# A change to a kernel

A Trainium2 kernel in raw Bass for eight cores. Each change is traced through the code before it is run; then its result is given, and at the end why.

## The inputs

From the reference program:

~~~python
D_MODEL = 1024
BATCH = 8
SEQ = 2048
DEPTH = 2
N_MIXERS = 2
GMLP_CHUNK = 128
GMLP_WIDTH = 2 * D_MODEL
GMLP_GROUPS = 8
GMLP_GROUP_DIM = GMLP_WIDTH // GMLP_GROUPS
N_HEADS = 8
HEAD_DIM = D_MODEL // N_HEADS
MOBA_BLOCK = 256
MOBA_TOPK = 3
MOBA_QCHUNK = 16
ROPE_THETA = 10000.0
D_FF = 2816
CONV_WIDTH = 3
EPS = 1e-6
NEG_INF = -1e30
N_A_LAYERS = (DEPTH + 1) // 2
N_B_LAYERS = DEPTH // 2
def setup_inputs(seed: int = 0) -> dict:
    key = jax.random.key(seed)
    ks = jax.random.split(key, 16)
    f32 = jnp.float32
    nrm = lambda k, shape, s: jax.random.normal(k, shape, f32) * s
    return {
        "x": nrm(ks[0], (BATCH, SEQ, D_MODEL), 1.0),
        "mix_norm": 1.0 + nrm(ks[1], (DEPTH, D_MODEL), 0.05),
        "a_w_in": nrm(ks[2], (N_A_LAYERS, D_MODEL, 2 * GMLP_WIDTH), D_MODEL ** -0.5),
        "a_v_gain": 1.0 + nrm(ks[3], (N_A_LAYERS, GMLP_WIDTH), 0.05),
        "a_w_s": nrm(ks[4], (N_A_LAYERS, GMLP_GROUPS, GMLP_CHUNK, GMLP_CHUNK), GMLP_CHUNK ** -0.5),
        "a_b_s": 1.0 + nrm(ks[5], (N_A_LAYERS, GMLP_GROUPS, GMLP_CHUNK), 0.1),
        "a_w_out": nrm(ks[6], (N_A_LAYERS, GMLP_WIDTH, D_MODEL), GMLP_WIDTH ** -0.5),
        "b_w_qkv": nrm(ks[7], (N_B_LAYERS, D_MODEL, 3 * D_MODEL), D_MODEL ** -0.5),
        "b_w_o": nrm(ks[8], (N_B_LAYERS, D_MODEL, D_MODEL), D_MODEL ** -0.5),
        "ffn_norm": 1.0 + nrm(ks[9], (DEPTH, D_MODEL), 0.05),
        "ffn_w_up": nrm(ks[10], (DEPTH, D_MODEL, 2 * D_FF), D_MODEL ** -0.5),
        "ffn_conv_w": nrm(ks[11], (DEPTH, CONV_WIDTH, 2 * D_FF), CONV_WIDTH ** -0.5),
        "ffn_conv_b": nrm(ks[12], (DEPTH, 2 * D_FF), 0.02),
        "ffn_w_down": nrm(ks[13], (DEPTH, D_FF, D_MODEL), D_FF ** -0.5),
        "final_norm": 1.0 + nrm(ks[14], (D_MODEL,), 0.05),
    }
~~~

## The kernel

This version passes the check below. Parts that the changes do not touch are left out, as marked.

~~~python
import numpy as np
import concourse.bass as bass
import concourse.mybir as mybir
from concourse.bass_utils import run_bass_kernel_spmd
F32 = mybir.dt.float32
BF16 = mybir.dt.bfloat16
I32 = mybir.dt.int32
AF = mybir.ActivationFunctionType
ALU = mybir.AluOpType
AX = mybir.AxisListType
D = 1024
SEQ = 2048
# ... lines 13 to 48 left out
def slab_offsets():
    offs = {}
    o = 0
    for k, n in slab_defs().items():
# ... lines 53 to 57 left out
        self.sem = nc.alloc_semaphore(name)
        self.at = {step: by * (n + 1) for n, step in enumerate(steps)}
        self.last = by * len(self.at)
NORMS = (0, 2, 1, 3, 4)
HALVES = range(2)
TILES = range(4)
CHUNKS = range(8)
HEADS = range(8)
def act_squares(g, tt, c):
    return g != 0 or tt == 0 and c % 2 == 0
SQ = [(0, tt, c) for tt in TILES for c in CHUNKS]
SQ += [(2, tt, c) for c in CHUNKS for tt in range(2)] + [(2, tt, c) for tt in (2, 3) for c in CHUNKS]
SQ += [(g, tt, c) for g in (1, 3, 4) for tt in TILES for c in CHUNKS]
SQ_SLOT = {k: n % 4 for n, k in enumerate(k for k in SQ if k[0] != 3)}
SQ_BEFORE = {k: m for m, k in zip([k for k in SQ if k[0] != 3], [k for k in SQ if k[0] != 3][4:])}
for _tt in TILES:
    for _c in CHUNKS:
        SQ_SLOT[3, _tt, _c] = _c
        if _tt:
            SQ_BEFORE[3, _tt, _c] = (3, _tt - 1, _c)
NT = [(g, tt) for g in NORMS for tt in TILES]
SUMS_BEHIND = {4: ((1, 6), (1, 7)), 5: ((0, 0), (0, 1)), 6: ((0, 2), (0, 3), (0, 4)), 7: ((0, 5),)}
def tile_by_tile(tiles):
    return [(dc, tt) for dc in range(4) for tt in tiles] + [(dc, tt) for tt in tiles for dc in range(4, 8)]
def mixed_behind(p):
    lag = 5 if p <= 6 else max(0, 5 - (p - 5) // 2)
    return p - lag
def mix_after(p):
    return range(max(0, mixed_behind(p - 1) + 1), mixed_behind(p) + 1) if p > 0 else range(max(0, mixed_behind(0) + 1))
STEPS = [(t, n) for t in TILES for n in range(2 * t + 2)]
# ... lines 88 to 94 stand in the diff
def ropes_of(h):
    return [u for u in units_of(h) if u < 8]
ROPE = {(h, u): 8 * h + n for h in range(8) for n, u in enumerate(ropes_of(h))}
ROPES = sorted(ROPE, key=ROPE.get)
def first_col(t, n):
    return 256 if n == 2 * t + 1 else 0
def masked_cols(t, n):
    if t < 2 or n > 2 * t:
        return None
    return (256, 512) if n == 2 * t else (0, 512)
def chunks_in(h, i):
    if h == 7:
        return []
    first = i + sum(STEPS[k][1] == 0 for k in range(i))
    return [first, first + 1] if STEPS[i][1] == 0 else [first]
OUT_IN_LAST = {4: (0, 0, 2), 5: (0, 2, 4), 6: (0, 4, 6), 7: (0, 6, 7), 8: (0, 7, 8),
# ... lines 111 to 137 stand in the diff
    if h == 3:
        return [("wo", 0, tt, dc) for tt in range(3) for dc in range(8)] + [("out", 3, 3)] + [("wo", 0, 3, dc) for dc in range(8)]
    last = [("wo", 1, 3, dc) for dc in range(8)]
    return [("out", 7, 3)] + last + [("stat", 2), ("stat", 3)]
def bank_users():
    order = [("unit", 0, u) for u in units_of(0)] + [("gate", 0)]
    for h in range(8):
        for i in range(NS):
            order += [("unit", h + 1, units_of(h + 1)[c // 2]) for c in chunks_in(h, i) if c % 2 == 0]
            order += extras_in(h, i)
        order += extras_behind(h)
    bank, before, last = {}, {}, {}
    b = 1
    for user in order:
        b = OTHER_UNITS.index(user[2]) % 2 if user[0] == "unit" and user[1] else 1 - b
        bank[user], before[user], last[b] = b, last.get(b), user
    return bank, before
BANK, BEFORE = bank_users()
def bank_done_before(h, i):
    t, n = STEPS[i]
    if n == 2 * t + 1:
        return h, t, 0
    if n == 0 and t > 0:
        return h, t - 1, 1
    if n == 0 and h > 0:
        return h - 1, 3, 1
    return None
def step_ahead(h, i, by):
    g = h * NS + i + by
    return (g // NS, g % NS) if g < 8 * NS else None
def slab_order():
    seq = []
    for half in HALVES:
        seq += [("Wv%d_%d" % (vb, kh), half) for vb in range(4) for kh in range(2)]
        seq += [("Wu%d" % fc, half) for fc in range(16)]
        seq += [("Wo%d" % dc, half) for dc in range(8 if half == 0 else 4)]
    def ffn(l):
        for G in range(2):
# ... lines 176 to 178 left out
    for h in HEADS:
# ... lines 180 to 185 left out
def build_nc():
# ... lines 187 to 196 left out
    def alloc(name, shape, dt, at=None):
        n = 2 if dt == BF16 else 4
        for s_ in shape[1:]:
            n *= s_
        off = sb_off[0] if at is None else at
        off = (off + 63) // 64 * 64
        assert off + n <= SB_LIMIT, (name, off, n)
        t = nc.alloc_sbuf_tensor_at(name, list(shape), dt, offset=off)
        if at is None:
            sb_off[0] = off + n
        return t
# ... lines 208 to 211 left out
    ident = alloc("ident", [128, 128], BF16)
    ones = alloc("ones", [128, 128], BF16)
    epst = alloc("epst", [128, 1], F32)
    wsb_at = (sb_off[0] + 63) // 64 * 64
# ... lines 216 to 221 left out
    kmb = alloc("kmb", [128, 8], BF16)
# ... lines 223 to 254 left out
    attnT = alloc("attnT", [128, 4, SEQ], BF16)
    qT, kT, vh = [], [], []
    set_at = sb_off[0]
    for s_ in range(2):
        qT.append(alloc("qT%d" % s_, [128, SEQ], BF16))
        kT.append(alloc("kT%d" % s_, [128, SEQ], BF16))
        vh.append(alloc("vh%d" % s_, [128, 16, 130], BF16))
# ... lines 262 to 267 left out
    assert sb_off[0] <= conv_at
    sb_off[0] = conv_at
    kf = alloc("kf", [128, 640], F32, at=conv_at)
    pT = [alloc("pT%d" % i, [128, 2, 512], BF16) for i in range(2)] + [pT2]
    r1 = alloc("r1", [128, 2, 512], F32)
    mrep3 = [alloc("mrep3_0", [128, 3, 512], BF16)]
    assert sb_off[0] <= conv_at + 11264
    sb_off[0] = conv_at + 11264 + 16384
    mrep2 = alloc("mrep2", [128, 4, 512], BF16)
    mrep3.append(alloc("mrep3_1", [128, 3, 512], BF16))
    late = cst_at + 4 * C_WS
    r2 = alloc("r2", [128, 2, 512], F32, at=late)
    an = alloc("an", [128, 2, 2, 2, 128], BF16, at=late + 4096)
    mrow = alloc("mrow", [8, 1024], BF16, at=late + 6144)
    cm = alloc("cm", [128, 128], BF16, at=wsb_at)
    mrep3d = alloc("mrep3d", [128, 256], BF16, at=wsb_at + 1024)
    gm = alloc("gm", [128, 8, 8], F32, at=small_at)
# ... lines 285 to 290 stand in the diff
    pb = [pair[0][:, 0, :], pair[0][:, 1, :], pair[1][:, 0, :], pair[1][:, 1, :]] + [p[:, :] for p in single]
    o_bank = single[0:2]
    a_bank = single[2:4]
    O_STEP = 132
    SIX = {0: (0, 1, 2, 3, 4, 5), 1: (0, 1, 2, 3, 6, 7)}
    STAT = {0: (6, 7), 2: (6, 7), 1: (4, 5), 4: (6, 7)}
    def sig(name, steps, by=1):
        return Signal(nc, name, steps, by)
    SLABS = slab_order()
    SLAB_AT = {key: i for i, key in enumerate(SLABS)}
    w_landed = [sig("w_landed%d" % s, [i for i in range(len(SLABS)) if i % SLOTS == s], 16) for s in range(SLOTS)]
    def slab(name, turn=0):
        i = SLAB_AT[(name, turn)]
        return wslots[i % SLOTS], w_landed[i % SLOTS].sem, w_landed[i % SLOTS].at[i]
    wx_landed = [sig("wx_landed%d" % i, ["Wo", 0, 1], 16) for i in range(4)]
    cst_in = [sig("cst_in%d" % i, [0], 16) for i in range(2)]
    x_in = {(tt, hf): sig("x_in%d_%d" % (tt, hf), [0], 16) for tt in TILES for hf in HALVES}
# ... lines 308 to 313 left out
    setup = sig("setup", ["ident", "ones", "eps", "msk", "half", "freq0", "sign", "wsb"])
    angle = sig("angle", SINCOS + ["signed"])
    masks_set = sig("masks_set", ["cm", "elig", "negb", "ones_v0", "ones_v1"])
# ... lines 317 to 322 left out
    y_dve = sig("y_dve", [(g, tt, c) for g, tt in NT for c in CHUNKS])
    VB = [(half, vb, ch) for half in HALVES for vb in range(4) for ch in CHUNKS]
    UT = [(half, fc, tt) for half in HALVES for fc in range(16) for tt in range(2)]
    WO_ORDER = [[(dc, tt) for dc in CHUNKS for tt in range(2)], tile_by_tile(range(2))]
    WO = [(half, dc, tt) for half in HALVES for dc, tt in WO_ORDER[half]]
    v_mm, v_gelu, v_sq = sig("v_mm", VB), sig("v_gelu", VB), sig("v_sq", VB)
    ssq_zero, ss_sum, rv_sqrt, rv_ok = (sig(n, HALVES) for n in ("ssq_zero", "ss_sum", "rv_sqrt", "rv_ok"))
    v_scaled = sig("v_scaled", [(half, ch) for half in HALVES for ch in CHUNKS])
    u_mm, u_gelu, s_mm, t1_ok, us_ok = (sig(n, UT) for n in ("u_mm", "u_gelu", "s_mm", "t1_ok", "us_ok"))
    wo_mm, wo_add = sig("wo_mm", WO), sig("wo_add", WO)
    LG = [(l, G) for l in range(2) for G in range(2)]
    UP = [(l, G, n) for l, G in LG for n in range(44)]
    DN_ORDER = [[(dc, tt) for dc in CHUNKS for tt in TILES], tile_by_tile(TILES)]
    DN = [(l, G, dc, tt) for l, G in LG for dc, tt in DN_ORDER[G]]
    pad_ok = sig("pad_ok", [(l, w) for l in range(2) for w in "gu"])
    up_mm = sig("up_mm", [(*k, w) for k in UP for w in "gu"])
    evac = sig("evac", [(*k, w) for k in UP for w in ("ag", "tg", "au", "tu")])
    tap = sig("tap", [(*k, w) for k in UP for w in ("g1", "u1", "g0", "u0")])
    gate_gelu, act_ok = sig("gate_gelu", UP), sig("act_ok", UP)
    dn_mm, dn_add = sig("dn_mm", DN), sig("dn_add", DN)
# ... lines 343 to 355 stand in the diff
    mask_out = sig("mask_out", HEADS, 16)
    mask_in2, mask_in3 = sig("mask_in2", HEADS, 32), sig("mask_in3", HEADS, 48)
    score_mm, p_exp, pv_mm = sig("score_mm", ST), sig("p_exp", ST), sig("pv_mm", ST)
    p_own = sig("p_own", [(h, i) for h, i in ST if STEPS[i][1] >= 2 * STEPS[i][0]])
    p_sel = sig("p_sel", [(h, i) for h, i in ST if masked_cols(*STEPS[i])])
    rec_ok, an_ok = sig("rec_ok", OB), sig("an_ok", OB)
    turn_mm, at_ok = sig("turn_mm", OT), sig("at_ok", OT)
    wb_mm, wb_add = sig("wb_mm", WB), sig("wb_add", WB)
    slab_done = {}
    for half in HALVES:
        for vb in range(4):
            for kh in range(2):
                slab_done["Wv%d_%d" % (vb, kh), half] = (v_mm, (half, vb, 7))
        for fc in range(16):
            slab_done["Wu%d" % fc, half] = (u_mm, (half, fc, 1))
        for dc in range(8 if half == 0 else 4):
# ... lines 372 to 377 left out
    for h in HEADS:
# ... lines 379 to 383 left out
    def wait_h(e, g, tt, c):
        if g == 0:
            e.wait_ge(x_in[tt, c // 4].sem, x_in[tt, c // 4].last)
        elif g == 2:
            e.wait_ge(wo_add.sem, wo_add.at[tt // 2, c, tt % 2])
        elif g == 3:
            e.wait_ge(wb_add.sem, wb_add.at[1, tt, c])
        else:
            e.wait_ge(dn_add.sem, dn_add.at[0 if g == 1 else 1, 1, c, tt])
    def ts(tt):
        return slice(tt * 512, (tt + 1) * 512)
    def gain(g, c):
        return cst[:, C_GAIN + g * 8 + c:C_GAIN + g * 8 + c + 1]
    def cw(l, chunk, k):
        o = C_CW + (l * 44 + chunk) * 3 + k
        return cst[:, o:o + 1]
    def cb(l, chunk):
        o = C_CB + l * 44 + chunk
# ... lines 402 to 407 stand in the diff
        for c in cs:
            if c == 0 and g == 3:
                pe_take(e, "stat", tt)
            elif c == 0 and tt >= 2:
                e.wait_ge(rs_ln.sem, rs_ln.at[g, tt - 2])
            if act_squares(g, tt, c):
                e.wait_ge(sq_act.sem, sq_act.at[g, tt, c])
            else:
                e.wait_ge(sq_dve.sem, sq_dve.at[g, tt, c])
            if (g, tt, c) == (0, 0, 0):
                e.wait_ge(setup.sem, setup.at["ones"])
            e.matmul(bank, lhsT=ones[:, :], rhs=(sqb3 if g == 3 else sqb)[:, SQ_SLOT[g, tt, c], :], start=c == 0,
                     stop=c == 7).then_inc(stat_mm.sem, 1)
    def pe_wait_y(e, g, tt, c):
        e.wait_ge(y_dve.sem, y_dve.at[g, tt, c])
    def pe_gmlp_v(e, half):
        for vb in range(4):
            wv = []
            for kh in range(2):
                wt, landed, value = slab("Wv%d_%d" % (vb, kh), half)
                wv.append(wt[:, :].rearrange("p (k c) -> p k c", k=4))
                if vb > 0 or half > 0:
                    e.wait_ge(landed, value)
            for ch in CHUNKS:
# ... lines 432 to 441 left out
                elif half > 0:
                    e.wait_ge(wo_add.sem, wo_add.at[(0, *WO_ORDER[0][(12, 13, 14, 15, 10, 11)[i]])])
                for k in CHUNKS:
# ... lines 445 to 447 left out
                    if vb == 0 and ch % 4 == 0:
                        pe_wait_y(e, 0, t0 // 512, k)
                    mm = e.matmul(pb[i % 6], lhsT=yT[:, k, t0:t0 + 128], rhs=wv[k // 4][:, k % 4, :], start=k == 0, stop=k == 7)
                mm.then_inc(v_mm.sem, 1)
    def pe_gmlp_u(e, half, p):
        fc, tt = p // 2, p % 2
# ... lines 454 to 461 left out
        for k in CHUNKS:
            mm = e.matmul(pb[p % 4], lhsT=wu[:, k, :], rhs=yT[:, k, ts(half * 2 + tt)], start=k == 0, stop=k == 7)
        mm.then_inc(u_mm.sem, 1)
    def pe_gmlp_mix(e, half, q):
        fc, tt = q // 2, q % 2
        if q >= 4:
            e.wait_ge(t1_ok.sem, t1_ok.at[half, (q - 4) // 2, q % 2])
        elif q < 2:
# ... lines 470 to 475 left out
        for c4 in range(4):
            mm = e.matmul(pb[4 + q % 4][:, c4 * 128:(c4 + 1) * 128], lhsT=vtm[:, tt * 4 + c4, fc * 128:(fc + 1) * 128],
                          rhs=wsb[:, fc // 2, :], start=True, stop=True)
        mm.then_inc(s_mm.sem, 1)
    def pe_gmlp_out(e, half):
        for m, (dc, tt) in enumerate(WO_ORDER[half]):
# ... lines 482 to 489 left out
            wo = wt[:, 0:2048].rearrange("p (k c) -> p k c", k=16)
# ... lines 491 to 494 left out
            for k in range(16):
                mm = e.matmul(pb[m % 6], lhsT=wo[:, k, :], rhs=uT[:, k, ts(tt)], start=k == 0, stop=k == 15)
            mm.then_inc(wo_mm.sem, 1)
# ... lines 498 to 503 left out
    def pe_gmlp(e):
        for half in HALVES:
# ... lines 506 to 511 left out
    def pe_ffn(e, l):
        g = 2 + l
        for G in range(2):
            for j in range(11):
# ... lines 516 to 518 left out
                for tt in TILES:
                    n = 4 * j + tt
                    for b, w in enumerate("gu"):
# ... lines 522 to 524 left out
                        elif G == 1:
                            e.wait_ge(dn_add.sem, dn_add.at[l, 0, 6 + bank // 4, bank % 4])
                        elif l == 0 and bank < 6:
                            e.wait_ge(wo_add.sem, wo_add.at[(1, *WO_ORDER[1][(12, 13, 14, 15, 10, 11)[bank]])])
                        for k in CHUNKS:
                            if G == 0 and j == 0 and b == 0:
                                pe_wait_y(e, g, tt, k)
                            mm = e.matmul(pb[bank], lhsT=wu[:, k, b, :], rhs=yT[:, k, ts(tt)], start=k == 0, stop=k == 7)
                        mm.then_inc(up_mm.sem, 1)
                        if G == 0 and n == 0 and b == 0:
                            pe_sums(e, g, 3, (6, 7) if l == 0 else CHUNKS)
            for m, (dc, tt) in enumerate(DN_ORDER[G]):
# ... lines 537 to 549 left out
                    e.wait_ge(dn_add.sem, dn_add.at[(l, G, *DN_ORDER[G][m - len(banks)])])
                for k in range(11):
                    mm = e.matmul(pb[banks[m % len(banks)]], lhsT=wd[:, k, :], rhs=actT[:, k, ts(tt)], start=k == 0, stop=k == 10)
                mm.then_inc(dn_mm.sem, 1)
                if G == 1 and dc >= 4:
                    for back, c in SUMS_BEHIND[dc]:
                        if tt >= back:
                            pe_sums(e, 1 if l == 0 else 4, tt - back, (c,))
    def pe_take(e, *user):
        before = BEFORE[user]
        if before is None:
            last = DN_ORDER[1][28 + BANK[user]]
            e.wait_ge(dn_add.sem, dn_add.at[(0, 1, *last)])
            return
        what, at = before[0], before[1:]
        if what == "unit" and at[1] < 8:
            e.wait_ge(r1_ok.sem, r1_ok.at[at])
# ... lines 567 to 575 stand in the diff
            e.wait_ge(rs_ln.sem, rs_ln.at[3, at[0]])
        else:
            e.wait_ge(wb_add.sem, wb_add.at[at])
    def pe_chunk(e, h, c):
        u, half = units_of(h)[c // 2], c % 2
        kind, tt = UNITS[u]
        bank = bank_of("unit", h, u)
        if c == 0:
            wt, landed, value = slab("Wqk%d" % h)
            e.wait_ge(landed, value)
        if (u, half) == (8, 0):
            wt, landed, value = slab("Wvh%d" % h)
            e.wait_ge(landed, value)
        if half == 0:
            pe_take(e, "unit", h, u)
        if kind == "v":
            wvh = slab("Wvh%d" % h)[0][:, 0:1024].rearrange("p (k c) -> p k c", k=8)
            for c4 in range(2 * half, 2 * half + 2):
                tch = tt * 4 + c4
                for k in CHUNKS:
                    mm = e.matmul(bank[:, c4 * 128:(c4 + 1) * 128], lhsT=yT[:, k, tch * 128:(tch + 1) * 128], rhs=wvh[:, k, :],
                                  start=k == 0, stop=k == 7)
        else:
            wqk = slab("Wqk%d" % h)[0][:, 0:2048].rearrange("p (k b c) -> p k b c", k=8, b=2)
            for k in range(4 * half, 4 * half + 4):
                if h == 0 and kind == "k":
                    pe_wait_y(e, 1, tt, k)
# ... lines 603 to 627 stand in the diff
    def pe_wo(e, hg, tt, dc):
        wt, landed, value = slab("Wob%d_%d" % (hg, dc // 4))
        wo = wt[:, (dc % 4) * 512:(dc % 4 + 1) * 512].rearrange("p (k c) -> p k c", k=4)
        if tt == 0 and dc % 4 == 0:
            e.wait_ge(landed, value)
        if dc == 0:
            e.wait_ge(at_ok.sem, at_ok.at[hg * 4 + 3, tt])
        pe_take(e, "wo", hg, tt, dc)
        for k in range(4):
# ... lines 637 to 647 stand in the diff
        else:
            pe_wo(e, *at)
    def pe_score(e, h, i):
        t, n = STEPS[i]
        c0, s, g = first_col(t, n), h % 2, h * NS + i
        if n == 0 and t < 2:
# ... lines 654 to 659 stand in the diff
                          rhs=qT[s][:, t * 512 + c0:(t + 1) * 512], start=True, stop=True)
        mm.then_inc(score_mm.sem, 1)
    def pe_pv(e, h, i):
        t, n = STEPS[i]
        s, p = h % 2, pT[(h * NS + i) % 3]
        if masked_cols(t, n):
            e.wait_ge(p_sel.sem, p_sel.at[h, i])
        elif n >= 2 * t:
            e.wait_ge(p_own.sem, p_own.at[h, i])
        else:
            e.wait_ge(p_exp.sem, p_exp.at[h, i])
        if n == 2 * t:
            e.wait_ge(vh_ok.sem, vh_ok.at[h, 8 + t])
        for x in range(2):
            if n == 0 and h * 4 + t > 0:
                before = h * 4 + t - 1
                e.wait_ge(an_ok.sem, an_ok.at[before // 4, before % 4, x])
            for j in range(2):
                kt = 2 * n + j
                for qi in range(2):
                    ql = 2 * x + qi
                    if kt <= 4 * t + ql:
                        mm = e.matmul(o_bank[x][:, qi * O_STEP:qi * O_STEP + 129], lhsT=p[:, j, ql * 128:(ql + 1) * 128],
                                      rhs=vh[s][:, kt, 0:129], start=kt == 0 and qi == 0, stop=kt == 4 * t + ql, skip_group_check=True)
        mm.then_inc(pv_mm.sem, 1)
    def pe_attn(e):
# ... lines 686 to 689 left out
        pe_gate(e, 0)
        for i in range(AHEAD):
            pe_score(e, 0, i)
        for h in HEADS:
            for i in range(NS):
                ahead = step_ahead(h, i, AHEAD)
                if ahead:
                    pe_score(e, *ahead)
                for c in chunks_in(h, i):
                    pe_chunk(e, h + 1, c)
                for extra in extras_in(h, i):
                    pe_extra(e, *extra)
                pe_pv(e, h, i)
            for extra in extras_behind(h):
# ... lines 704 to 706 left out
        if (g, tt, c) in SQ_BEFORE:
            e.wait_ge(stat_mm.sem, stat_mm.at[SQ_BEFORE[g, tt, c]])
    def act_square(e, g, tt, c):
        wait_h(e, g, tt, c)
        square_slot_free(e, g, tt, c)
        e.activation(out=(sqb3 if g == 3 else sqb)[:, SQ_SLOT[g, tt, c], :], in_=hT[:, c, ts(tt)], func=AF.Square).then_inc(sq_act.sem, 1)
    def rs_of(g, tt):
        return (rs3 if g == 3 else rs)[:, tt % 2, :]
    def act_rsqrt(e, g, tt):
# ... lines 716 to 722 left out
        bank = bank_of("stat", tt)[:, :] if g == 3 else pb[STAT[g][tt % 2]]
# ... lines 724 to 726 left out
    def act_gmlp(e):
# ... lines 728 to 730 left out
        for half in HALVES:
# ... lines 732 to 748 left out
            for p in range(32):
                fc, tt = p // 2, p % 2
                e.wait_ge(u_mm.sem, u_mm.at[half, fc, tt])
                e.activation(out=uT[:, fc, ts(tt)], in_=pb[p % 4], func=AF.Gelu_apprx_tanh).then_inc(u_gelu.sem, 1)
# ... lines 753 to 771 left out
    def act_ffn(e, l):
        for G in range(2):
            for n in range(44):
                j, tt, i = n // 4, n % 4, (44 * G + n) % R
                jj, c0 = G * 11 + j, 2 + 512 * (n % 4)
                for b, w, a, t, chunk in ((0, "g", ag, tg, jj), (1, "u", au, tu, 22 + jj)):
# ... lines 778 to 781 left out
                    elif G == 1:
                        e.wait_ge(tap.sem, tap.at[l, 0, 43, w + "0"])
                    e.activation(out=a[:, c0:c0 + 512], in_=bank[:, :], func=AF.Copy).then_inc(evac.sem, 1)
                    if n >= 3:
                        e.wait_ge(act_ok.sem, act_ok.at[l, G, n - 3])
                    elif G == 1:
# ... lines 788 to 792 left out
        for tt in TILES:
# ... lines 794 to 800 left out
    def act_unit(e, h, u):
        kind, tt = UNITS[u]
        if kind == "v":
            e.wait_ge(unit_mm.sem, unit_mm.at[h, u])
            e.activation(out=vh[h % 2][:, tt * 4:(tt + 1) * 4, 0:128], in_=bank_of("unit", h, u)[:, :].rearrange("p (a c) -> p a c", a=4),
                         func=AF.Copy).then_inc(vh_ok.sem, 1)
        if u == 5:
            act_key_means(e, h)
    def act_key_means(e, h):
        e.wait_ge(rope_ok.sem, rope_ok.at[h, 3])
        e.wait_ge(km_zero.sem, km_zero.at[h])
        if h > 0:
            e.wait_ge(gate_mm.sem, gate_mm.at[h - 1])
        for n in range(8):
            e.activation(out=junk_k[:, n % 2, :], in_=kT[h % 2][:, n * 256:(n + 1) * 256], func=AF.Copy, accum_out=km32[:, n:n + 1]).then_inc(km_sum.sem, 1)
            if n >= 1:
                e.wait_ge(km_sum.sem, km_sum.at[h, n - 1])
        e.wait_ge(km_sum.sem, km_sum.at[h, 7])
        e.activation(out=kmb[:, :], in_=km32[:, :], func=AF.Copy, scale=1.0 / 256).then_inc(km_ok.sem, 1)
    def act_exp(e, h, i):
        c0, g = first_col(*STEPS[i]), h * NS + i
        e.wait_ge(score_mm.sem, score_mm.at[h, i])
        if g == 0:
            e.wait_ge(masks_set.sem, masks_set.at["negb"])
        if g >= 3:
            e.wait_ge(pv_mm.sem, pv_mm.at[(g - 3) // NS, (g - 3) % NS])
        e.activation(out=pT[g % 3][:, :, c0:512], in_=pair[g % 2][:, :, c0:512], func=AF.Exp, scale=scale).then_inc(p_exp.sem, 1)
    def act_turned(e, h, t):
# ... lines 829 to 835 stand in the diff
                act_square(e, 3, extra[2], extra[3])
# ... lines 837 to 849 stand in the diff
                if h == 7 and i > 0:
                    act_squares_of(e, extras_in(7, i - 1))
                for extra in extras_in(h, i):
                    if extra[0] == "out":
                        act_turned(e, *extra[1:])
                if h == 7 and i in (10, 16):
                    act_rsqrt(e, 3, 0 if i == 10 else 1)
            if h == 7:
                act_squares_of(e, extras_in(7, NS - 1))
            for extra in extras_behind(h):
                if extra[0] == "out":
                    act_turned(e, *extra[1:])
                act_squares_of(e, [extra])
        act_rsqrt(e, 3, 2)
        act_rsqrt(e, 3, 3)
    def dve_setup(e):
        e.wait_ge(iota_done.sem, iota_done.at["io_f"])
        e.tensor_single_scalar(out=ident[:, :], in_=io_f[:, 0:128], scalar=0.0, op=ALU.is_equal).then_inc(setup.sem, 1)
# ... lines 868 to 872 left out
        e.wait_ge(setup.sem, setup.at["half"])
# ... lines 874 to 881 left out
    def dve_angle(e, w, n):
# ... lines 883 to 895 left out
        elif n == 2:
            e.tensor_copy(out=s_kf[:, :], in_=s_ktmp[:, :]).then_inc(angle.sem, 1)
        elif n in (3, 4):
# ... lines 899 to 905 left out
    def dve_square(e, g, tt, c):
# ... lines 907 to 910 left out
        e.tensor_tensor(out=(sqb3 if g == 3 else sqb)[:, SQ_SLOT[g, tt, c], :], in0=hT[:, c, ts(tt)], in1=hT[:, c, ts(tt)],
                        op=ALU.mult).then_inc(sq_dve.sem, 1)
    def dve_y(e, g, tt, cs):
        for c in cs:
# ... lines 915 to 917 left out
            e.scalar_tensor_tensor(out=hT[:, c, ts(tt)] if g == 4 else yT[:, c, ts(tt)], in0=hT[:, c, ts(tt)], scalar=gain(g, c),
                                   in1=rs_of(g, tt), op0=ALU.mult, op1=ALU.mult).then_inc(y_dve.sem, 1)
    def dve_mixed(e, half, q):
        fc, tt = q // 2, q % 2
# ... lines 922 to 933 left out
        e.tensor_tensor(out=uT[:, fc, ts(tt)], in0=t1[:, tt, :], in1=uT[:, fc, ts(tt)], op=ALU.mult).then_inc(us_ok.sem, 1)
    def dve_gmlp(e):
        e.memset(ssq[:, :, :], 0.0).then_inc(ssq_zero.sem, 1)
        for tt in TILES:
# ... lines 938 to 942 left out
        for half in HALVES:
# ... lines 944 to 957 left out
            for m, (dc, tt) in enumerate(WO_ORDER[half]):
                gs = ts(half * 2 + tt)
# ... lines 960 to 967 left out
    def dve_ffn(e, l):
# ... lines 969 to 972 left out
        for G in range(2):
# ... lines 974 to 988 left out
            for m, (dc, tt) in enumerate(DN_ORDER[G]):
                e.wait_ge(dn_mm.sem, dn_mm.at[l, G, dc, tt])
                e.tensor_tensor(out=hT[:, dc, ts(tt)], in0=pb[banks[m % len(banks)]], in1=hT[:, dc, ts(tt)], op=ALU.add).then_inc(dn_add.sem, 1)
# ... lines 992 to 998 left out
    def dve_gate(e, l, G, n):
# ... lines 1000 to 1002 left out
        e.tensor_tensor(out=actT[:, n // 4, ts(n % 4)], in0=tg[:, i, :], in1=tu[:, i, :], op=ALU.mult).then_inc(act_ok.sem, 1)
    def dve_attn_consts(e):
# ... lines 1005 to 1010 left out
        e.tensor_scalar(out=negb[:, :, :], in0=elig[:, :, :], scalar1=-1.0, scalar2=1e30, op0=ALU.add, op1=ALU.mult).then_inc(masks_set.sem, 1)
        for s in range(2):
            e.memset(vh[s][:, :, 128:130], 1.0).then_inc(masks_set.sem, 1)
    def dve_rope(e, h, u):
        k, cols = ROPE[h, u], ts(UNITS[u][1])
        e.wait_ge(unit_mm.sem, unit_mm.at[h, u])
        if k == 0:
            e.wait_ge(cos_in.sem, cos_in.last)
            e.wait_ge(sin_in.sem, sin_in.last)
        if k >= 2:
            e.wait_ge(rope_ok.sem, rope_ok.at[ROPES[k - 2]])
        e.tensor_tensor(out=r2[0:64, k % 2, :], in0=bank_of("unit", h, u)[64:128, :], in1=sinT[64:128, cols], op=ALU.mult).then_inc(r2_ok.sem, 1)
        e.tensor_tensor(out=r2[64:128, k % 2, :], in0=bank_of("unit", h, u)[0:64, :], in1=sinT[0:64, cols], op=ALU.mult).then_inc(r2_ok.sem, 1)
        e.tensor_tensor(out=r1[:, k % 2, :], in0=bank_of("unit", h, u)[:, :], in1=cosT[:, cols], op=ALU.mult).then_inc(r1_ok.sem, 1)
    def dve_unit(e, h, u):
        if u < 8:
            dve_rope(e, h, u)
        if u == 4:
            if h > 0:
# ... lines 1030 to 1039 stand in the diff
            e.max(out=top[:, a, :], in_=gm[:, a, :]).then_inc(gate_top.sem, 1)
        e.wait_ge(gate_top.sem, gate_top.at[h, 7])
        e.tensor_tensor(out=rank[:, :, :], in0=gm[:, :, :], in1=top[:, :, 2:3].to_broadcast([128, 8, 8]), op=ALU.is_ge).then_inc(gate.sem, 1)
# ... lines 1043 to 1053 stand in the diff
        if n >= 2 * t:
            own = bass.AP(tensor=p, offset=(n - 2 * t) * 256, ap=[[1024, 128], [512 + 128, 2], [1, 128]])
            e.wait_ge(p_exp.sem, p_exp.at[h, i])
            e.tensor_tensor(out=own, in0=own, in1=cm[:, :].unsqueeze(1).to_broadcast([128, 2, 128]), op=ALU.min).then_inc(p_own.sem, 1)
        if masked_cols(t, n):
            a, b = masked_cols(t, n)
            if n == 0:
                mask_in = mask_in2 if t == 2 else mask_in3
                e.wait_ge(mask_in.sem, mask_in.at[h])
            if n == 2 * t:
                rows = (mrep2d if t == 2 else mrep3d)[:, :]
            else:
                rows = mrep2[:, n, :] if t == 2 else mrep3[n // 3][:, n % 3, :]
            e.wait_ge(p_exp.sem, p_exp.at[h, i])
            e.tensor_tensor(out=p[:, :, a:b], in0=p[:, :, a:b], in1=rows.unsqueeze(1).to_broadcast([128, 2, b - a]),
                            op=ALU.min).then_inc(p_sel.sem, 1)
    def dve_normalize(e, h, t, x):
        last = STEPS.index((t, 2 * t + x))
        e.wait_ge(pv_mm.sem, pv_mm.at[h, last])
        tiles = o_bank[x][:, 0:2 * O_STEP].rearrange("p (a c) -> p a c", a=2)
        n = h * 4 + t
        if n > 0:
            e.wait_ge(an_ok.sem, an_ok.at[(n - 1) // 4, (n - 1) % 4, x])
        if n > 1:
            e.wait_ge(turn_mm.sem, turn_mm.at[(n - 2) // 4, (n - 2) % 4])
        e.reciprocal(out=rec[:, x, :], in_=tiles[:, :, 128]).then_inc(rec_ok.sem, 1)
        e.wait_ge(rec_ok.sem, rec_ok.at[h, t, x])
        e.tensor_tensor(out=an[:, t % 2, x, :, :], in0=tiles[:, :, 0:128], in1=rec[:, x, :].unsqueeze(2).to_broadcast([128, 2, 128]),
                        op=ALU.mult).then_inc(an_ok.sem, 1)
    def dve_wo(e, hg, tt, dc):
        e.wait_ge(wb_mm.sem, wb_mm.at[hg, tt, dc])
        if hg == 1:
# ... lines 1086 to 1096 stand in the diff
            dve_unit(e, 0, u)
            if n == 0:
                dve_y(e, 1, 3, CHUNKS)
        dve_attn_consts(e)
        dve_gates(e, 0)
        dve_masks(e, 0, 0)
        for h in HEADS:
            for i in range(NS):
                done = bank_done_before(h, i)
                if done and not (h == 4 and i == 0):
                    dve_normalize(e, *done)
                after = step_ahead(h, i, 1)
                if after:
                    dve_masks(e, *after)
# ... lines 1111 to 1116 stand in the diff
                    dve_y(e, 3, 0, (i - 12,))
            if h % 4 == 3:
                dve_normalize(e, h, 3, 1)
            for extra in extras_behind(h):
                dve_extra(e, *extra)
                if extra == ("out", 7, 3):
                    dve_y(e, 3, 1, (0, 1))
                if extra[:3] == ("wo", 1, 3) and extra[3] < 6:
                    dve_y(e, 3, 1, (extra[3] + 2,))
            if h == 7:
                dve_y(e, 3, 2, CHUNKS)
    def pool_program(e):
        issued = [0]
        def load_through(key, ahead=SLOTS - 1):
            while issued[0] < min(SLAB_AT[key] + 1 + ahead, len(SLABS)):
                i = issued[0]
# ... lines 1133 to 1164 left out
        for h in HEADS:
            load_through(("Wqk%d" % h, 0))
            for u in ropes_of(h):
# ... lines 1168 to 1171 left out
                e.tensor_tensor(out=(qT if kind == "q" else kT)[h % 2][:, ts(tt)], in0=r1[:, k % 2, :], in1=r2[:, k % 2, :],
# ... lines 1173 to 1179 left out
    def sp_program(e):
        def load_x(tt, hf):
            e.dma_start(out=hT[:, 4 * hf:4 * hf + 4, ts(tt)], in_=xT_d[4 * hf:4 * hf + 4, :, ts(tt)].rearrange("c p t -> p c t")
# ... lines 1183 to 1189 left out
        landed("Wv0_0")
        load_x(1, 0)
        load_x(1, 1)
        landed("Wv1_0")
        e.dma_start(out=cst[:, C_LATE:], in_=consts_d[:, C_LATE:]).then_inc(cst_in[1].sem, 16)
        load_x(2, 0)
        load_x(2, 1)
        landed("Wv2_0")
        load_x(3, 0)
        load_x(3, 1)
        e.wait_ge(angle.sem, angle.at["signed"])
        e.dma_start(out=tab_d[0], in_=s_sin[:, :]).then_inc(tab_out[0].sem, 16)
        e.wait_ge(table.sem, table.at["cos"])
        e.dma_start(out=tab_d[1], in_=s_cos[:, :]).then_inc(tab_out[1].sem, 16)
        for t_ in tab_out:
            e.wait_ge(t_.sem, t_.last)
        e.wait_ge(act_ok.sem, act_ok.at[0, 1, 43])
# ... lines 1207 to 1213 stand in the diff
                e.wait_ge(p_sel.sem, p_sel.at[h - 1, STEPS.index((2, 4))])
            e.dma_start(out=mrep2[:, :, :], in_=mask_d[h][0:4, 0:512].partition_broadcast(128)).then_inc(mask_in2.sem, 16)
            e.dma_start(out=mrep2d[:, :], in_=mask_d[h][4, 256:512].partition_broadcast(128)).then_inc(mask_in2.sem, 16)
            if h > 0:
                e.wait_ge(p_sel.sem, p_sel.at[h - 1, STEPS.index((3, 6))])
            for part in range(2):
                e.dma_start(out=mrep3[part][:, :, :], in_=mask_d[h][3 * part:3 * part + 3, 512:1024].partition_broadcast(128)
                            ).then_inc(mask_in3.sem, 16)
            e.dma_start(out=mrep3d[:, :], in_=mask_d[h][6, 768:1024].partition_broadcast(128)).then_inc(mask_in3.sem, 16)
        for tt in range(3):
            e.wait_ge(y_dve.sem, y_dve.at[4, tt, 7])
            e.dma_start(out=out_d[:, :, ts(tt)].rearrange("c p t -> p c t"), in_=hT[:, :, ts(tt)]).then_inc(out_done.sem, 16)
        for c in (0, 2, 4, 6):
            e.wait_ge(y_dve.sem, y_dve.at[4, 3, c + 1])
            e.dma_start(out=out_d[c:c + 2, :, ts(3)].rearrange("c p t -> p c t"), in_=hT[:, c:c + 2, ts(3)]).then_inc(out_done.sem, 16)
        e.wait_ge(out_done.sem, out_done.last)
    with nc.Block() as block:
# ... lines 1231 to 1313 left out
def kernel(x, mix_norm, a_w_in, a_v_gain, a_w_s, a_b_s, a_w_out, b_w_qkv, b_w_o,
# ... lines 1315 to 1321 left out
    for b in range(8):
        xT = np.ascontiguousarray(x[b].T).reshape(8, 128, SEQ)
        in_maps.append({"xT": xT, "consts": consts, "wts": wts})
    res = run_bass_kernel_spmd(nc, in_maps, core_ids=list(range(8)))
    outs = []
    for b in range(8):
        oT = res.results[b]["outT"].reshape(D, SEQ)
        outs.append(np.ascontiguousarray(oT.T))
    return np.stack(outs, axis=0).astype(np.float32)
~~~

## The check

Each version is built for the chip and then run in the instruction-level simulator with its race detector on. The run must end, and the outputs must be finite and agree with the reference within bounds. A version can fail by a data race, a semaphore race, a deadlock, NaN or inf, wrong values, a read of memory that it has not written, or a refusal by the build. The simulator fills memory that was never written with NaN and refuses most reads of bytes that still belong to an earlier tile.

## Change 1, to the kernel above

~~~diff
--- before.py
+++ after.py
@@ -88,7 +88,7 @@
 NS = len(STEPS)
 UNITS = [("k", 0), ("k", 1), ("k", 2), ("k", 3), ("q", 2), ("q", 3), ("q", 0), ("q", 1), ("v", 0), ("v", 1), ("v", 2), ("v", 3)]
 AHEAD = 2
-FIRST_UNITS = (0, 1, 2, 8, 9, 10, 4, 3, 5, 6, 7, 11)
+FIRST_UNITS = (8, 9, 10, 0, 1, 2, 4, 3, 5, 6, 7, 11)
 OTHER_UNITS = (0, 1, 8, 2, 3, 9, 4, 5, 10, 6, 7, 11)
 def units_of(h):
     return FIRST_UNITS if h == 0 else OTHER_UNITS
@@ -111,27 +111,25 @@
                9: (1, 0, 2), 10: (1, 2, 4), 11: (1, 4, 5), 12: (1, 5, 6), 13: (1, 6, 7), 14: (1, 7, 8),
                15: (2, 0, 2), 16: (2, 2, 4), 17: (2, 4, 6), 18: (2, 6, 7), 19: (2, 7, 8)}
 def extras_in(h, i):
-    x = []
-    if i == 0 and h == 0:
-        x.append(("flip", 0))
-    if i == (1 if h == 7 else 0) and h not in (0, 4):
-        x.append(("out", h - 1, 3))
-    if i == 3:
-        x.append(("out", h, 0))
-    if i == 8:
-        x.append(("out", h, 1))
-    if i == (13 if h == 7 else 15):
-        x.append(("out", h, 2))
-    if h < 7 and i == 14:
-        x.append(("gate", h + 1))
-    if h < 7 and i == 17:
-        x.append(("flip", h + 1))
+    if h < 7:
+        return []
+    x = [("out", *at) for at in {1: [(6, 3)], 3: [(7, 0)], 8: [(7, 1)], 13: [(7, 2)]}.get(i, [])]
     if h == 7 and i in OUT_IN_LAST:
         tt, a, b = OUT_IN_LAST[i]
         x += [("wo", 1, tt, dc) for dc in range(a, b)]
     if h == 7 and i in (9, 15):
         x.append(("stat", 0 if i == 9 else 1))
     return x
+def beside_scores(h, i):
+    if i == 1:
+        return [("flip", h, 0), ("flip", h, 1)]
+    if h == 7:
+        return []
+    if i == 5:
+        return ([("out", h - 1, 3, 1)] if h not in (0, 4) else []) + [("out", h, 0, 0)]
+    return {11: [("out", h, 1, 0)], 19: [("gate", h + 1, 0), ("out", h, 2, 1)]}.get(i, [])
+HALF_OF = {x[:3] if x[0] == "out" else x[:2]: (h * NS + i, x[-1])
+           for h in range(8) for i in range(NS) for x in beside_scores(h, i)}
 def extras_behind(h):
     if h % 4 != 3:
         return []
@@ -285,6 +283,7 @@
     rank = alloc("rank", [128, 8, 8], F32, at=small_at + 256)
     negb = alloc("negb", [128, 8, 8], F32, at=small_at + 512)
     elig = alloc("elig", [128, 8, 8], BF16, at=small_at + 768)
+    graw = alloc("graw", [128, 64], F32, at=wsb_at + 256)
     nm = alloc("nm", [128, 8, 8], BF16, at=small_at + 896)
     pair = [nc.alloc_psum_tensor("pair%d" % i, [128, 2, 512], F32) for i in range(2)]
     single = [nc.alloc_psum_tensor("pb%d" % i, [128, 512], F32) for i in range(4, 8)]
@@ -343,13 +342,17 @@
     HU = [(h, u) for h in HEADS for u in units_of(h)]
     ST = [(h, i) for h in HEADS for i in range(NS)]
     OB = [(h, t, x) for h in HEADS for t in TILES for x in range(2)]
-    OT = [(h, t) for h in HEADS for t in TILES]
+    OT = [("out", h, 3) for h in (3, 6, 7)] + [("out", 7, t) for t in range(3)]
+    place = {("out", 3, 3): 80 - 0.5, ("out", 6, 3): 141, ("out", 7, 0): 143, ("out", 7, 1): 148, ("out", 7, 2): 153, ("out", 7, 3): 160}
+    place.update({k: v[0] - AHEAD - 0.1 for k, v in HALF_OF.items() if k[0] == "out"})
+    OT = [k[1:] for k in sorted(place, key=place.get)]
     WB = [(hg, tt, dc) for hg in range(2) for tt in TILES for dc in CHUNKS]
     unit_mm = sig("unit_mm", HU)
     r1_ok, rope_ok = sig("r1_ok", ROPES), sig("rope_ok", ROPES)
     r2_ok = sig("r2_ok", ROPES, 2)
     vh_ok = sig("vh_ok", [(h, u) for h in HEADS for u in range(8, 12)])
-    km_zero, km_ok, gate_mm, flip_mm, mrow_ok = (sig(n, HEADS) for n in ("km_zero", "km_ok", "gate_mm", "flip_mm", "mrow_ok"))
+    km_zero, km_ok, gate_mm, gate_out = (sig(n, HEADS) for n in ("km_zero", "km_ok", "gate_mm", "gate_out"))
+    flip_mm, mrow_ok = (sig(n, [(h, half) for h in HEADS for half in HALVES]) for n in ("flip_mm", "mrow_ok"))
     km_sum = sig("km_sum", [(h, n) for h in HEADS for n in range(8)])
     gate = sig("gate", [(h, w) for h in HEADS for w in ("gm", "top", "nm")])
     gate_top = sig("gate_top", [(h, a) for h in HEADS for a in range(8)])
@@ -402,6 +405,17 @@
         return cst[:, o:o + 1]
     def bank_of(*user):
         return a_bank[BANK[user]]
+    def beside(key, cols):
+        g, half = HALF_OF[key]
+        return pair[g % 2][:, half, 0:cols]
+    def out_place(h, t):
+        if ("out", h, t) in BANK:
+            return bank_of("out", h, t)[:, 0:256].bitcast(BF16)
+        return beside(("out", h, t), 256).bitcast(BF16)
+    def gate_place(h):
+        return bank_of("gate", h)[:, 0:64] if h == 0 else beside(("gate", h), 64)
+    def flip_place(h, half):
+        return pair[(h * NS + 1) % 2][0:8, half, 0:256].bitcast(BF16)
     scale = float(128 ** -0.5)
     def pe_sums(e, g, tt, cs):
         bank = bank_of("stat", tt)[:, :] if g == 3 else pb[STAT[g][tt % 2]]
@@ -567,9 +581,7 @@
         elif what == "unit":
             e.wait_ge(vh_ok.sem, vh_ok.at[at])
         elif what == "gate":
-            e.wait_ge(gate.sem, gate.at[at[0], "gm"])
-        elif what == "flip":
-            e.wait_ge(mrow_ok.sem, mrow_ok.at[at[0]])
+            e.wait_ge(gate_out.sem, gate_out.at[at[0]])
         elif what == "out":
             e.wait_ge(at_ok.sem, at_ok.at[at])
         elif what == "stat":
@@ -603,25 +615,25 @@
                 mm = e.matmul(bank[:, :], lhsT=wqk[:, k, "qk".index(kind), :], rhs=yT[:, k, ts(tt)], start=k == 0, stop=k == 7)
         if half == 1:
             mm.then_inc(unit_mm.sem, 1)
-    def pe_gate(e, h):
-        pe_take(e, "gate", h)
+    def pe_gate(e, h, half=None):
+        if h == 0:
+            pe_take(e, "gate", h)
         e.wait_ge(km_ok.sem, km_ok.at[h])
         e.wait_ge(rope_ok.sem, rope_ok.at[h, 5])
         for a in range(8):
-            mm = e.matmul(bank_of("gate", h)[:, a * 8:(a + 1) * 8], lhsT=qT[h % 2][:, (8 + a) * 128:(9 + a) * 128], rhs=kmb[:, :],
+            mm = e.matmul(gate_place(h)[:, a * 8:(a + 1) * 8], lhsT=qT[h % 2][:, (8 + a) * 128:(9 + a) * 128], rhs=kmb[:, :],
                           start=True, stop=True)
         mm.then_inc(gate_mm.sem, 1)
-    def pe_flip_mask(e, h):
-        pe_take(e, "flip", h)
+    def pe_flip_mask(e, h, half):
         e.wait_ge(gate.sem, gate.at[h, "nm"])
-        rows = bank_of("flip", h)[0:8, :].bitcast(BF16)
-        for a in range(8):
-            mm = e.transpose(rows[:, a * 128:(a + 1) * 128], nm[:, a, :], ident[:, :])
+        for a in range(4 * half, 4 * half + 4):
+            mm = e.transpose(flip_place(h, half)[:, (a % 4) * 128:(a % 4 + 1) * 128], nm[:, a, :], ident[:, :])
         mm.then_inc(flip_mm.sem, 1)
-    def pe_turn_out(e, h, t):
-        pe_take(e, "out", h, t)
+    def pe_turn_out(e, h, t, half=None):
+        if ("out", h, t) in BANK:
+            pe_take(e, "out", h, t)
         e.wait_ge(an_ok.sem, an_ok.at[h, t, 1])
-        turned = bank_of("out", h, t)[:, :].bitcast(BF16)
+        turned = out_place(h, t)
         for ql in range(4):
             mm = e.transpose(turned[:, ql * 128:(ql + 1) * 128], an[:, t % 2, ql // 2, ql % 2, :], ident[:, :])
         mm.then_inc(turn_mm.sem, 1)
@@ -637,11 +649,7 @@
             mm = e.matmul(bank_of("wo", hg, tt, dc)[:, :], lhsT=wo[:, k, :], rhs=attnT[:, k, ts(tt)], start=k == 0, stop=k == 3)
         mm.then_inc(wb_mm.sem, 1)
     def pe_extra(e, what, *at):
-        if what == "gate":
-            pe_gate(e, *at)
-        elif what == "flip":
-            pe_flip_mask(e, *at)
-        elif what == "out":
+        if what == "out":
             pe_turn_out(e, *at)
         elif what == "stat":
             pe_sums(e, 3, at[0], CHUNKS)
@@ -654,6 +662,20 @@
             e.wait_ge(rope_ok.sem, rope_ok.at[h, UNITS.index(("q", t))])
         if g >= 2:
             e.wait_ge(p_exp.sem, p_exp.at[(g - 2) // NS, (g - 2) % NS])
+            for x in beside_scores((g - 2) // NS, (g - 2) % NS):
+                if x[0] == "out":
+                    e.wait_ge(at_ok.sem, at_ok.at[x[1], x[2]])
+                elif x[0] == "gate":
+                    e.wait_ge(gate_out.sem, gate_out.at[x[1]])
+                else:
+                    e.wait_ge(mrow_ok.sem, mrow_ok.at[x[1], x[2]])
+        for x in beside_scores(h, i):
+            if x[0] == "out":
+                pe_turn_out(e, *x[1:])
+            elif x[0] == "gate":
+                pe_gate(e, *x[1:])
+            else:
+                pe_flip_mask(e, *x[1:])
         for j in range(2):
             kt = 2 * n + j
             mm = e.matmul(pair[g % 2][:, j, c0:512], lhsT=kT[s][:, kt * 128:(kt + 1) * 128],
@@ -829,7 +851,23 @@
         e.wait_ge(turn_mm.sem, turn_mm.at[h, t])
         if h == 4:
             e.wait_ge(wb_mm.sem, wb_mm.at[0, t, 7])
-        e.activation(out=attnT[:, h % 4, ts(t)], in_=bank_of("out", h, t)[:, :].bitcast(BF16)[:, 0:512], func=AF.Copy).then_inc(at_ok.sem, 1)
+        e.activation(out=attnT[:, h % 4, ts(t)], in_=out_place(h, t), func=AF.Copy).then_inc(at_ok.sem, 1)
+    def act_beside(e, h, i):
+        for x in beside_scores(h, i):
+            if x[0] == "out":
+                act_turned(e, x[1], x[2])
+            elif x[0] == "gate":
+                act_gate_out(e, x[1])
+            else:
+                e.wait_ge(flip_mm.sem, flip_mm.at[h, x[2]])
+                if h > 0:
+                    e.wait_ge(mask_out.sem, mask_out.at[h - 1])
+                e.activation(out=mrow[:, 512 * x[2]:512 * x[2] + 512], in_=flip_place(h, x[2]), func=AF.Copy).then_inc(mrow_ok.sem, 1)
+    def act_gate_out(e, h):
+        e.wait_ge(gate_mm.sem, gate_mm.at[h])
+        if h > 0:
+            e.wait_ge(gate.sem, gate.at[h - 1, "gm"])
+        e.activation(out=graw[:, :], in_=gate_place(h), func=AF.Copy).then_inc(gate_out.sem, 1)
     def act_squares_of(e, extras):
         for extra in extras:
             if extra[0] == "wo" and extra[1] == 1 and act_squares(3, extra[2], extra[3]):
@@ -837,13 +875,16 @@
     def act_attn(e):
         for u in units_of(0):
             act_unit(e, 0, u)
+        act_gate_out(e, 0)
         for i in range(AHEAD):
             act_exp(e, 0, i)
+            act_beside(e, 0, i)
         for h in HEADS:
             for i in range(NS):
                 ahead = step_ahead(h, i, AHEAD)
                 if ahead:
                     act_exp(e, *ahead)
+                    act_beside(e, *ahead)
                 for c in chunks_in(h, i):
                     if c % 2 == 1:
                         act_unit(e, h + 1, units_of(h + 1)[c // 2])
@@ -1030,10 +1071,10 @@
                 e.wait_ge(km_ok.sem, km_ok.at[h - 1])
             e.memset(km32[:, :], 0.0).then_inc(km_zero.sem, 1)
     def dve_gates(e, h):
-        e.wait_ge(gate_mm.sem, gate_mm.at[h])
+        e.wait_ge(gate_out.sem, gate_out.at[h])
         if h == 0:
             e.wait_ge(masks_set.sem, masks_set.at["negb"])
-        e.tensor_tensor(out=gm[:, :, :], in0=bank_of("gate", h)[:, 0:64].rearrange("p (a b) -> p a b", a=8), in1=negb[:, :, :],
+        e.tensor_tensor(out=gm[:, :, :], in0=graw[:, :].rearrange("p (a b) -> p a b", a=8), in1=negb[:, :, :],
                         op=ALU.add).then_inc(gate.sem, 1)
         e.wait_ge(gate.sem, gate.at[h, "gm"])
         for a in range(8):
@@ -1043,11 +1084,6 @@
         e.wait_ge(gate.sem, gate.at[h, "top"])
         e.scalar_tensor_tensor(out=nm[:, :, :], in0=rank[:, :, :], scalar=BIG, in1=elig[:, :, :], op0=ALU.mult,
                                op1=ALU.mult).then_inc(gate.sem, 1)
-    def dve_mask_rows(e, h):
-        e.wait_ge(flip_mm.sem, flip_mm.at[h])
-        if h > 0:
-            e.wait_ge(mask_out.sem, mask_out.at[h - 1])
-        e.tensor_copy(out=mrow[:, :], in_=bank_of("flip", h)[0:8, :].bitcast(BF16)).then_inc(mrow_ok.sem, 1)
     def dve_masks(e, h, i):
         t, n = STEPS[i]
         p = pT[(h * NS + i) % 3]
@@ -1086,11 +1122,7 @@
             e.wait_ge(wb_add.sem, wb_add.at[0, tt, dc])
         e.tensor_tensor(out=hT[:, dc, ts(tt)], in0=bank_of("wo", hg, tt, dc)[:, :], in1=hT[:, dc, ts(tt)], op=ALU.add).then_inc(wb_add.sem, 1)
     def dve_extra(e, what, *at):
-        if what == "gate":
-            dve_gates(e, *at)
-        elif what == "flip":
-            dve_mask_rows(e, *at)
-        elif what == "wo":
+        if what == "wo":
             dve_wo(e, *at)
     def dve_attn(e):
         for n, u in enumerate(units_of(0)):
@@ -1111,6 +1143,8 @@
                 for c in chunks_in(h, i):
                     if c % 2 == 1:
                         dve_unit(e, h + 1, units_of(h + 1)[c // 2])
+                if h < 7 and i == 17:
+                    dve_gates(e, h + 1)
                 for extra in extras_in(h, i):
                     dve_extra(e, *extra)
                 if h == 7 and 12 <= i:
@@ -1207,7 +1241,7 @@
         e.dma_start(out=sinT[:, :], in_=tab_d[0]).then_inc(sin_in.sem, 16)
         e.dma_start(out=cosT[:, :], in_=tab_d[1]).then_inc(cos_in.sem, 16)
         for h in HEADS:
-            e.wait_ge(mrow_ok.sem, mrow_ok.at[h])
+            e.wait_ge(mrow_ok.sem, mrow_ok.at[h, 1])
             e.dma_start(out=mask_d[h], in_=mrow[:, :]).then_inc(mask_out.sem, 16)
             e.wait_ge(mask_out.sem, mask_out.at[h])
             if h > 0:
~~~

### Trace

1. Hunks in order.
   - `FIRST_UNITS` now begins `8, 9, 10, 0, 1, 2`. This touches head 0's unit order and so `HU`, `BANK` and `BEFORE`.
   - `extras_in` is empty for h < 7. `beside_scores` and `HALF_OF` move outs, gates and flips next to score steps 1, 5, 11, 19.
   - `graw` is new: 256 bytes per partition at `wsb_at + 256`.
   - `OT` is re-sorted by `place`. `gate_out` is new, and `flip_mm` and `mrow_ok` are per half.
   - `beside` and `flip_place` point into `pair[g % 2]`, and so do `out_place` and `gate_place` except for the outs and the gate that are in `BANK`.
   - `pe_take` waits `gate_out` for a gate. The flip branch is gone.
   - `pe_gate`, `pe_flip_mask`, `pe_turn_out` write the new places. `pe_score` gains waits and calls.
   - ACT gains `act_beside` and `act_gate_out`. DVE reads `graw` and loses `dve_mask_rows`.
   - DVE calls `dve_gates(e, h + 1)` at i == 17. SP waits `mrow_ok.at[h, 1]`.

2. Do side results overlap scores? Steps: t=0 is i 0–1, t=1 is 2–5, t=2 is 6–11, t=3 is 12–19. `first_col` gives 256 at i = 1, 5, 11, 19, exactly the `beside_scores` steps. Scores there fill columns 256–511 of both halves. Outs and flips take fp32 columns 0–255, gates 0–63. At i=19 the gate takes half 0 and out(h,2) half 1; at i=5 out(h-1,3) takes half 1 and out(h,0) half 0. The bytes are disjoint.

3. The Trainium skill's PSUM page makes any two engines in one bank and quadrant collide, even at different columns. Could ACT read a side result while PE writes the score? ACT runs `act_exp(e, *ahead)` before `act_beside`, and the exp waits `score_mm`, issued after the side work. PE's next use of that pair, g+2, waits `p_exp` of g and then `at_ok`, `gate_out` or `mrow_ok` for each side item. Both directions are held. A score's `start=True` clears bits only, and transposes and gate products do not accumulate across instructions.

4. Does `OT` match emission? Step 5 items have place 2.9, in dict order (h-1,3), (h,0), which is the list order. Step 11 gives 8.9 and step 19 gives 16.9. (3,2) is 76.9, (3,3) is 79.5, (4,0) is 82.9. (6,2) is 136.9, (6,3) is 141, then 143, 148, 153, 160. PE and ACT both follow this, so counts agree.

5. Does anything wait in a circle? Gate h+1 is issued in PE iteration 17. Unit 5 is index 7, chunks 14 and 15: i=11 gives 14, i=12 gives 15 and 16. So rope 5 and the key means precede it. out(h,2) there needs `an_ok[h,2,1]`, normalized at DVE i=12. ACT iteration 17 evacuates the gate, DVE i=17 reads it, and flip h+1 in PE iteration 19 needs `nm` from that. out(h,0) in PE iteration 3 needs the normalize at DVE i=2, which follows pv step 1. The first trip: PE gate 0, ACT `act_gate_out(e, 0)`, DVE `dve_gates(e, 0)`, then flip 0 in `pe_score(0, 1)`. ACT waits for that score only after issuing the gate copy. No cycle appears.

6. Who guards `graw` and `nm`? ACT writes `graw` after `gate.at[h - 1, "gm"]`, and DVE reads after `gate_out`. `nm` of head h+1 is written after `gate_out[h+1]`, hence after `gate_mm[h+1]`, which follows flip h on PE. `cm` ends at `wsb_at + 256` and `mrep3d` starts at +1024; the place of `mrep2d` and `top` is in left-out lines. `mrow` halves are written in ACT's strict FIFO, so count 2h+2 covers both. ACT reading PSUM and writing SBUF is legal.

7. Now the unit order. Head 0 ran k0, k1, k2 first, then v0, v1, v2. It now runs v0, v1, v2 first. Who makes PE wait for `yT` of norm 1? In `pe_chunk` the only such line is `if h == 0 and kind == "k":` followed by `pe_wait_y(e, 1, tt, k)`, in the else branch. The v branch goes straight to `lhsT=yT[:, k, tch * 128:(tch + 1) * 128]`. Formerly k tile tt had always preceded v tile tt: 0,1,2 before 8,9,10 and 3 before 11. Now units 8, 9, 10 read tiles 0, 1, 2 ahead of any of those waits.

8. Could another wait cover it by transit? Units 8, 9, 10 get banks 0, 1, 0.
   - Unit 8 has no predecessor, so `pe_take` waits `dn_add.at[(0, 1, *last)]` with `DN_ORDER[1][28]` = (4, 3). Unit 9 waits entry 29, (5, 3).
   - Unit 10 waits `vh_ok` of unit 8, an ACT increment.
   - The remaining waits are the two slab landings, `Wqk0` and `Wvh0`.

   DVE may have issued y(1,0) before entry 28; its left-out lines decide that. For tile 2 it cannot: `SUMS_BEHIND[4]` has (1,6) and (1,7), so PE sums chunks 6 and 7 of tile 2 only behind dn entry (4,3). y(1,2) needs those sums through the reciprocal root, so it follows that sum and is not ordered by `dn_add` of entries 28 or 29.

9. Does `vh_ok(0, 8)` carry y(1,2)? ACT may have finished the roots of norm 1 before it evacuates unit 8. The `rs_of` slot is `tt % 2`, so the root of tile 3 reuses tile 1's slot, which can order y(1,1), not y(1,2). y(1,2) is eight DVE writes after the root, and no printed increment from them reaches PE before unit 10. Lines 686–689 of `pe_attn` are left out; no printed line there waits on `y_dve`, and formerly `pe_chunk` made that wait itself.

10. Consequence: DVE's `scalar_tensor_tensor` writes `yT[:, c, ts(2)]` while PE's unit 10 reads it, with nothing ordering them. The bytes hold the earlier norm's y, so values would be finite but stale if read early; with the detector on, the unordered pair itself is met first.

11. Remaining places: `HU` uses `units_of`, so `unit_mm` counts follow the new order. `ROPE` order for head 0 is unchanged at 0,1,2,4,3,5,6,7. DVE's first turn is now unit 8, which does nothing for u = 8, and then `dve_y(e, 1, 3, CHUNKS)` runs.

12. Weighing: the moved gates, flips and outs are closed by the `pe_score` waits and the exp-first order on ACT. The value units of head 0 have lost their cover for `yT`, for tile 2 on the printed lines and perhaps for tiles 0 and 1. The expected failure is a read/write race in SBUF between PE and DVE on `yT`. Stale values would rank second. An unseen wait, in `pe_attn` for one, would change this.

Verdict before the run: it fails with a data race (chance of passing: 8 in 100).

### Result

The version failed with a data race.

~~~text
RaceCondition: Single-core race (core 0)
READ(yT_44) without proper synchronization with prior op WRITE(yT_44) which is DVE instruction #822, but this READ is only synchronized with DVE instructions through #821.
Prior Instruction I-17278 : DVE TensorScalarPtr out=[dt.bfloat16@yT_44_set+9216:[[16384, 128], [1, 512]]] in=[dt.float32@hT_43_set+9216:[[16384, 128], [1, 512]], dt.float32@cst_45_set+12:[[2456, 128], [1, 1]], dt.float32@rs_87_set:[[1024, 128], [1, 512]]] op0=AluOpType.mult reverse0=False op1=AluOpType.mult reverse1=False apply_transpose=False is_tensor_scalar_addr=False is_scalar_tensor_tensor=True is_tensor_tensor_scan=False negate_second_output=False  update:S[y_dve]++1
Current Instruction I-4911 :  PE Matmult out=[dt.float32@pb6_set:[[512, 128], [1, 128]]] in=[dt.bfloat16@wslot3_53_set+512:[[2048, 128], [1, 128]], dt.bfloat16@yT_44_set+9216:[[16384, 128], [1, 128]]] start_tensor_calc=False stop_tensor_calc=False tile_size=(128, 128) tile_position=(0, 0) 
  Fi
~~~

## Trying a fix

Steps 7 to 10 found this fault. `yT_44` at +9216 is chunk 4, columns 1024 onward, hence tile 2: DVE #822 writes y(1, 2, 4), and PE's product into `pb6` is unit 10's first for that chunk. PE's synchronization ends at #821. The value branch needs `pe_wait_y` itself.

~~~diff
--- before.py
+++ after.py
@@ -606,4 +606,6 @@
                 tch = tt * 4 + c4
                 for k in CHUNKS:
+                    if h == 0 and c4 == 0:
+                        pe_wait_y(e, 1, tt, k)
                     mm = e.matmul(bank[:, c4 * 128:(c4 + 1) * 128], lhsT=yT[:, k, tch * 128:(tch + 1) * 128], rhs=wvh[:, k, :],
                                   start=k == 0, stop=k == 7)
~~~

The first 128-column block of each value unit waits for all eight chunks of its tile, so later blocks are covered too. No count changes, and the new unit order stays. The risk is a circle if a left-out line places a norm sum for y(1, 0) to y(1, 2) behind these units; the printed sums of tiles 0 to 2 all stand in the FFN. A fault of the moved gates, flips or outs could still show, but their waits look closed. Chance of passing: 86 in 100.

The patched version passed the check.

The pass bears out that the missing y wait was the only fault the check found; the patched version was not run on a chip. The patch cures it. The waits in units 8 and 9 were not tested alone, and unit 11's repeat what k unit 3 already waited for. Nothing of the change is given up, except that a value unit cannot start before its tile's y. The printed q units need no mend: each follows the k unit of its tile.

## Why change 1 failed

The rule comes from the Trainium skill's page Trainium Architecture — The Big Picture: engines run in parallel and are ordered only by semaphores. In the passing kernel k units 0, 1 and 2 made the y waits before the value units of the same tiles did their reads, so the value branch needed none of its own. On a chip PE could read the earlier norm's y, so the result can be wrong (not run).

The trace in hindsight. The forecast was right, by the real cause. Step 7 decided it: the v branch lacks a y wait, and the k units that held one now come later.

Step 10 is too wide: "with nothing ordering them" for `yT[:, c, ts(2)]`. PE was ordered through DVE #821, and the report falls on chunk 4, so chunks 0–3 were likely ordered. Step 8's "For tile 2 it cannot" and "is not ordered by `dn_add` of entries 28 or 29" rested on left-out DVE lines: PE increments `dn_mm` for entry 28 before it makes those sums, so the printed code does not fix whether DVE writes y(1,2) before or after those adds. Step 9's "no printed increment from them reaches PE" holds as worded, for the printed lines.

The result settles that the unseen lines hold no full wait on tile 2. Units 8 and 9, issued earlier, drew no report, so tiles 0 and 1 were likely covered. Step 4's `OT` order recounts correctly, and the patched version's pass showed no second fault in the moved gates, flips and outs, as steps 2 to 6 had argued.

To carry over. When a change reorders units that share an input, list which unit alone waited for each part of that input, and check that every unit moved ahead of it still has a wait covering the last part it reads.
